# A change to a kernel

A Trainium2 kernel in raw Bass for eight cores. Each change is traced through the code before it is run; then its result is given, and at the end why.

## The inputs

From the reference program:

~~~python
D_MODEL = 2048
BATCH = 8
SEQ = 2048
DEPTH = 1
HEAD_DIM = 128
FOX_HEADS = 8
MOBA_HEADS = 4
MEM_HEADS = 4
FOX_W = FOX_HEADS * HEAD_DIM
MOBA_W = MOBA_HEADS * HEAD_DIM
MEM_W = MEM_HEADS * HEAD_DIM
MIX_W = FOX_W + MOBA_W + MEM_W
IN_W = 3 * FOX_W + FOX_HEADS + 3 * MOBA_W + MEM_W
D_FF = 5632
N_MEM = 256
FOX_Q_BLOCK = 128
MOBA_BLOCK = 256
MOBA_TOPK = 3
MOBA_Q_CHUNK = 32
REL_BUCKETS = 32
REL_MAX_DIST = 128
EPS = 1e-6
NEG = -1e30
kernel_name = "hymba_fox_moba_macaron_layer"
def setup_inputs(seed: int = 0) -> dict:
    key = jax.random.key(seed)
    ks = jax.random.split(key, 24)
    f32 = jnp.float32
    def nrm(k, shape, fan_in):
        return jax.random.normal(k, shape, f32) * (fan_in ** -0.5)
    def gain(k, shape):
        return 1.0 + 0.05 * jax.random.normal(k, shape, f32)
    L = DEPTH
    return {
        "x": jax.random.normal(ks[0], (BATCH, SEQ, D_MODEL), f32),
        "mem": jax.random.normal(ks[1], (BATCH, N_MEM, D_MODEL), f32),
        "ffn1_norm": gain(ks[2], (L, D_MODEL)),
        "ffn1_w1": nrm(ks[3], (L, D_MODEL, D_FF), D_MODEL),
        "ffn1_w3": nrm(ks[4], (L, D_MODEL, D_FF), D_MODEL),
        "ffn1_w2": nrm(ks[5], (L, D_FF, D_MODEL), D_FF),
        "mix_norm": gain(ks[6], (L, D_MODEL)),
        "mem_norm": gain(ks[7], (L, D_MODEL)),
        "w_in": nrm(ks[8], (L, D_MODEL, IN_W), D_MODEL),
        "b_forget": jax.random.uniform(ks[9], (L, FOX_HEADS), f32, 1.0, 3.0),
        "w_mem_kv": nrm(ks[10], (L, D_MODEL, 2 * MEM_W), D_MODEL),
        "fox_q_gain": gain(ks[11], (L, HEAD_DIM)),
        "fox_k_gain": gain(ks[12], (L, HEAD_DIM)),
        "moba_q_gain": gain(ks[13], (L, HEAD_DIM)),
        "moba_k_gain": gain(ks[14], (L, HEAD_DIM)),
        "mem_q_gain": gain(ks[15], (L, HEAD_DIM)),
        "mem_k_gain": gain(ks[16], (L, HEAD_DIM)),
        "w_out": nrm(ks[17], (L, MIX_W, D_MODEL), MIX_W),
        "ffn2_norm": gain(ks[18], (L, D_MODEL)),
        "ffn2_w1": nrm(ks[19], (L, D_MODEL, D_FF), D_MODEL),
        "ffn2_w3": nrm(ks[20], (L, D_MODEL, D_FF), D_MODEL),
        "ffn2_w2": nrm(ks[21], (L, D_FF, D_MODEL), D_FF),
        "rel_bias": 0.1 * jax.random.normal(ks[22], (REL_BUCKETS, MOBA_HEADS), f32),
    }
~~~

## The kernel

This version passes the check below. Parts that the changes do not touch are left out, as marked.

~~~python
import math
from contextlib import ExitStack
import numpy as np
import ml_dtypes
import concourse.bass as bass
import concourse.mybir as mybir
from concourse.bass_utils import run_bass_kernel_spmd
F32 = mybir.dt.float32
BF16 = mybir.dt.bfloat16
AF = mybir.ActivationFunctionType
ALU = mybir.AluOpType
AX = mybir.AxisListType
D = 2048
S = 2048
DFF = 5632
EPS = 1e-6
SCALE = 128 ** -0.5
RS = math.sqrt(128.0)
NEGB = -30000.0
GW = 256
GV = 384
C_FQ, C_FK, C_FV, C_FF, C_BQ, C_BK, C_BV, C_CQ = 0, 1024, 2048, 3072, 3080, 3592, 4104, 4616
BLOCKS = [(0, 7), (14, 7), (28, 8)]
CELL = 256
KB = 1024
class Sched:
    NAMES = ["pe", "act", "dve", "pool", "sp"]
    def __init__(self, nc, es):
        self.nc, self.es = nc, es
        self.ops = {n: [] for n in self.NAMES}
        self.reg = {}
        self.lw = {}
        self.rd = {}
        self.dsem = {}
        self.dcount = {}
    def sb(self, name, shape, dt, off):
        h = self.nc.alloc_sbuf_tensor_at(name, list(shape), dt, offset=ARENA + off)
        row = int(np.prod(shape[1:]))
        self.reg[h.name] = ("s", off, row, 2 if dt == BF16 else 4)
        return h
    def psum(self, i):
        h = self.es.enter_context(self.nc.psum_tensor("ps%d" % i, [128, 512], F32))
        self.reg[h.name] = ("p", i, 512, 4)
        return h
# ... lines 45 to 92 left out
    def op(self, eng, fn, R=(), W=()):
        ev = (eng, len(self.ops[eng]))
        deps = self._rec(eng, R, W, ev)
        self.ops[eng].append([fn, deps, None])
        return ev
    def dma(self, eng, out, in_, sem, R=None, W=None, add=False, after=None):
        if sem not in self.dsem:
            self.dsem[sem] = self.es.enter_context(self.nc.semaphore("d_" + sem))
            self.dcount[sem] = 0
        prev = self.dcount[sem]
        self.dcount[sem] += 16
        ev = ("D" + sem, self.dcount[sem])
        deps = self._rec("dma:" + sem, [in_] if R is None else R, [out] if W is None else W, ev)
        if prev:
            deps.append(("D" + sem, prev))
        if after is not None:
            deps.append(after)
        kw = {"accum_op": ALU.add} if add else {}
        self.ops[eng].append([lambda e, o=out, i=in_: e.dma_start(out=o, in_=i, **kw), deps, sem])
        return ev
    def replay(self, block):
# ... lines 114 to 119 left out
        csem = {n: self.es.enter_context(self.nc.semaphore("c_" + n)) for n in self.NAMES}
# ... lines 121 to 153 left out
        block.vector(lambda e: run(e, "dve"))
        block.gpsimd(lambda e: run(e, "pool"))
        block.sync(lambda e: run(e, "sp"))
ARENA = 8320
def t5_bucket_np(d):
    d = np.asarray(d)
    n = np.maximum(d, 0)
    nf = np.maximum(n, 1).astype(np.float32)
    large = 16 + (np.log(nf / np.float32(16)) / np.float32(math.log(128 / 16)) * np.float32(16)).astype(np.int32)
    large = np.minimum(large, 31)
    return np.where(n < 16, n, large)
# ... lines 165 to 199 left out
QK_PAIRS = []
# ... lines 201 to 204 left out
NP = len(QK_PAIRS)
def build():
    nc = bass.Bass("TRN2", target_bir_lowering=False, dynamic_dma_scratch_size=8192)
    def din(name, shape, dt=F32):
        return nc.dram_tensor(name, list(shape), dt, kind="ExternalInput").ap()
    def dscr(name, shape, dt):
        return nc.dram_tensor(name, list(shape), dt, kind="Internal").ap()
# ... lines 212 to 230 left out
    out = nc.dram_tensor("out", [2, 8, 128, 2048], F32, kind="ExternalOutput").ap()
# ... lines 232 to 240 left out
    with ExitStack() as es:
        K = Sched(nc, es)
        op, dma, sb = K.op, K.dma, K.sb
        XA = sb("XA", [128, 7, 8, 512], BF16, 0)
        XB = sb("XB", [128, 7, 8, 512], BF16, 56 * KB)
        wraw = [sb("wraw%d" % i, [128, 4096], BF16, (112 + 8 * i) * KB) for i in range(3)]
        wcmb = sb("wcmb", [128, 5120], BF16, 136 * KB)
        tmp = {n: sb("t_" + n, [128, 512], F32, (148 + 2 * i) * KB)
               for i, n in enumerate(["e3", "e4", "e14", "w", "c12", "c21", "s12", "s11"])}
        yst = [sb("yst%d" % i, [128, 4, 512], F32, (164 + 8 * i) * KB) for i in range(2)]
        xst = [sb("xst%d" % i, [128, 4, 512], F32, (180 + 8 * i) * KB) for i in range(2)]
        rb = [sb("rb%d" % i, [128, 512], F32, (196 + 2 * i) * KB) for i in range(2)]
        tb = [sb("tb%d" % i, [128, 512], BF16, (200 + i) * KB) for i in range(2)]
        sqs = [sb("sq%d" % i, [128, 512], BF16, (202 + i) * KB) for i in range(2)]
        o = 204 * KB
        CK = sb("CK", [128, 1024], BF16, o)
        CV = sb("CV", [128, 1024], BF16, o + 2 * KB)
# ... lines 258 to 267 left out
        ACB = [sb("acb%d" % i, [128, 512], BF16, o + 2304 + 1024 * i) for i in range(2)]
# ... lines 269 to 278 left out
        for i in range(8):
            K.reg[psb[i][:, 0:1].tensor.name] = ("p", i, 512, 4)
        def flat(h):
            return h.ap().rearrange("p a b -> p (a b)")
        deferred = []
        def defer(n, fn):
            deferred.append([n, fn])
        def tick():
            snap = list(deferred)
            deferred.clear()
            for d in snap:
                if d[0] <= 1:
                    d[1]()
                else:
                    d[0] -= 1
                    deferred.append(d)
        def drain():
            while deferred:
                tick()
        bg = []
        def bgstep():
            if bg:
                bg.pop(0)()
        def tt(o_, a, b, alu, eng="dve"):
            return op(eng, lambda e: e.tensor_tensor(out=o_, in0=a, in1=b, op=alu), R=[a, b], W=[o_])
        def stt(o_, a, s, b, op0, op1):
            R = [a, b] + ([s] if not isinstance(s, float) else [])
            return op("dve", lambda e: e.scalar_tensor_tensor(out=o_, in0=a, scalar=s, in1=b, op0=op0, op1=op1), R=R, W=[o_])
        def ts(o_, a, s, op0, eng="dve"):
            R = [a] + ([s] if not isinstance(s, float) else [])
            return op(eng, lambda e: e.tensor_scalar(out=o_, in0=a, scalar1=s, scalar2=None, op0=op0), R=R, W=[o_])
        def vcopy(o_, a, eng="dve"):
            return op(eng, lambda e: e.tensor_copy(out=o_, in_=a), R=[a], W=[o_])
        def vset(o_, v, eng="dve"):
            return op(eng, lambda e: e.memset(o_, v), W=[o_])
        def acopy(o_, a):
            return op("act", lambda e: e.copy(out=o_, in_=a), R=[a], W=[o_])
        def actf(o_, a, func, bias=None, scale=1.0):
            R = [a] + ([bias] if bias is not None else [])
            kw = {} if bias is None else {"bias": bias}
            return op("act", lambda e: e.activation(out=o_, in_=a, func=func, scale=scale, **kw), R=R, W=[o_])
        def mm(o_, l, r, start, stop, skip=False):
            return op("pe", lambda e: e.matmul(o_, l, r, start=start, stop=stop, skip_group_check=skip), R=[l, r], W=[o_])
        def transp(o_, i_, idn):
            return op("pe", lambda e: e.transpose(o_, i_, idn), R=[i_, idn], W=[o_])
        tasks = []
        def add(src, nk, tag=()):
            tasks.append((src, nk, list(tag)))
            return len(tasks) - 1
        def w_load(t, R=()):
            if t < len(tasks):
                src, nk, tag = tasks[t]
                R = list(R) + tag
                dma("pool", wraw[t % 3][:, 0:4 * nk * 128], src, "wraw%d" % (t % 3), R=list(R))
        def w_views(t):
            nk = tasks[t][1]
            raw = wraw[t % 3][:, 0:4 * nk * 128].rearrange("p (q c n) -> p q c n", q=4, c=nk)
            cmb = wcmb[:, 0:5 * nk * 128].rearrange("p (q c n) -> p q c n", q=5, c=nk)
            return raw, cmb
        def w_prep(t):
            if t >= len(tasks):
                return []
            n = tasks[t][1] * 128
            A11, A12, A21, A22 = [wraw[t % 3][:, i * n:(i + 1) * n] for i in range(4)]
            c = [wcmb[:, i * n:(i + 1) * n] for i in range(5)]
            return [lambda: tt(c[0], A11, A12, ALU.add),
                    lambda: tt(c[1], A11, A22, ALU.add),
                    lambda: tt(c[2], A21, A22, ALU.add),
                    lambda: tt(c[3], A21, A11, ALU.subtract),
                    lambda: tt(c[4], A12, A22, ALU.subtract)]
        qcount = [0]
        pend, hold = {}, [-1]
        def quad(t, X, d22, d11, a12, a21, a22, a11, last_use=True, o12=None, o21=None, fresh=False):
            raw, cmb = w_views(t)
            nk = tasks[t][1]
            s = qcount[0] % 2
            qcount[0] += 1
            Z, b22, b11, b21 = ps[3 * s][:, :], ps[3 * s + 1][:, :], ps[3 * s + 2][:, :], ps[6][:, :]
            own = pend.pop(t, [])
            nxt = w_prep(t + 1) if last_use else []
            def pr(l):
                if l:
                    l.pop(0)()
            L = {1: (cmb, 1), 2: (cmb, 2), 3: (raw, 0), 4: (raw, 3), 5: (cmb, 0), 6: (cmb, 3), 7: (cmb, 4)}
            def prod(i, bank, start):
                v, q = L[i]
                for k in range(nk):
                    mm(bank, v[:, q, k, :], X[:, i - 1, k, :], start and k == 0, k == nk - 1, skip=True)
                tick()
            e3, e4, e14, w, c12, c21 = (tmp[n][:, :] for n in ("e3", "e4", "e14", "w", "c12", "c21"))
            c12 = c12 if o12 is None else o12
            c21 = c21 if o21 is None else o21
            d22 = b22 if d22 is None else d22
            d11 = b11 if d11 is None else d11
            if fresh:
                prod(5, b11, True)
            prod(3, b22, True)
            acopy(e3, b22)
            pr(own)
            prod(4, Z, True)
            acopy(e4, Z)
            while own:
                pr(own)
            if last_use and t + 3 != hold[0]:
                w_load(t + 3)
            if not fresh:
                prod(5, b11, True)
            tt(c12, e3, b11, ALU.subtract)
            a12(c12)
            if fresh:
                prod(2, b21, True)
                tt(c21, b21, e4, ALU.add)
            prod(1, Z, False)
            acopy(e14, Z)
            bgstep()
            if not fresh:
                prod(2, b21, True)
                tt(c21, b21, e4, ALU.add)
            tt(w, e14, c21, ALU.subtract)
            a21(c21)
            pr(nxt)
            prod(6, b22, False)
            tt(d22, b22, w, ALU.add)
            a22(d22)
            pr(nxt)
            prod(7, b11, False)
            tt(d11, b11, e14, ALU.add)
            pr(nxt)
            a11(d11)
            if nxt:
                pend[t + 1] = nxt
        sqc = [0]
        def nextsq():
            sqc[0] += 1
            return sqs[sqc[0] % 2][:, :]
        def stat_mm(q, th, first, last):
            mm(ps[7][:, :], sumD[th], q, first, last, skip=True)
        lnr = rb[1][0:64, :]
        def stats_finish():
            actf(lnr, ps[7][0:64, :], AF.Ln, bias=sml[0:64, 0:1])
            actf(lnr, lnr, AF.Exp, scale=-0.5)
            def bc(i):
                mm(ps[6][:, :], cf[0:64, 192 + 128 * i:320 + 128 * i], lnr, True, True)
                acopy(rb[i][:, :], ps[6][:, :])
            defer(3, lambda: bc(0))
            defer(5, lambda: bc(1))
        def x_comb(X, c, B12, B21):
            B11, nB22 = X[:, 1, c, :], X[:, 4, c, :]
            tt(X[:, 2, c, :], B12, nB22, ALU.add)
            tt(X[:, 3, c, :], B21, B11, ALU.subtract)
            tt(X[:, 0, c, :], B11, nB22, ALU.subtract)
            tt(X[:, 5, c, :], B11, B12, ALU.add)
            tt(X[:, 6, c, :], B21, nB22, ALU.subtract)
        def x_tile(X, c, xt, ni):
            g0, g1 = gT[:, ni * 16 + c:ni * 16 + c + 1], gT[:, ni * 16 + 8 + c:ni * 16 + 9 + c]
            ng1 = ngT[:, ni * 16 + 8 + c:ni * 16 + 9 + c]
            stt(tb[0][:, :], xt[:, 1, :], g0, rb[1][:, :], ALU.mult, ALU.mult)
            stt(X[:, 4, c, :], xt[:, 3, :], ng1, rb[1][:, :], ALU.mult, ALU.mult)
            stt(X[:, 1, c, :], xt[:, 0, :], g0, rb[0][:, :], ALU.mult, ALU.mult)
            stt(tb[1][:, :], xt[:, 2, :], g1, rb[0][:, :], ALU.mult, ALU.mult)
            x_comb(X, c, tb[0][:, :], tb[1][:, :])
        def rt(tp, c):
            return [("R", tp, c, i) for i in range(4)]
        RING2, RING3, RING4 = [(2, xst[0]), (3, xst[1])], [(2, xst[0]), (3, xst[1]), (1, yst[1])], [(2, xst[0]), (3, xst[1]), (1, yst[1]), (0, yst[0])]
        def xst_load(src, tag, tp, c, ring):
            i, b = ring[c % len(ring)]
            dma("sp", flat(b), src[tp, c], "xst%d" % i, R=rt(tp, c) if tag == "R" else [])
        def conv():
            def g(o_, i_, tag, n, after):
                dma("pool", o_, i_, "cv%d" % (n % 4), R=[], W=[tag], after=after)
            l = [(wob[i], wo[i], ("wo", i)) for i in range(8)]
            l += [(wdb[i], wd[1][2][i], ("wd", i)) for i in range(8)]
            return [lambda after, a=a, n=n: g(*a, n, after) for n, a in enumerate(l)]
        def xchunks(src, tag, tp, use, ring=RING2):
            la = len(ring) - 1
            def f(c):
                def g():
                    if c < 8:
                        xst_load(src, tag, tp, c, ring)
                    if c >= la:
                        use(c - la, ring[(c - la) % len(ring)][1])
                return g
            return [f(c) for c in range(8 + la)]
        def xbuild(X, src, tag, tp, ni):
            return xchunks(src, tag, tp, lambda c, x: x_tile(X, c, x, ni))
        def xstats(src, tag, tp):
            def use(c, x):
                for i in range(4):
                    q, th = nextsq(), i % 2
                    first, last = (c == 0 and i == 0), (c == 7 and i >= 2)
                    def go(i=i, q=q, th=th, first=first, last=last):
                        actf(q, x[:, i, :], AF.Square)
                        defer(2, lambda: stat_mm(q, th, first, last))
                    if i < 2:
                        go()
                    else:
                        defer(2, go)
                if c == 7:
                    defer(6, stats_finish)
            return xchunks(src, tag, tp, use, RING4)
        noop = lambda: None
        def both(*f):
            return lambda: [g() for g in f]
        noop1 = lambda v: None
        hb = [sb("hb%d" % i, [128, 4, 512], BF16, (164 + 4 * i) * KB) for i in range(2)]
        def xstash(src, tag, tp, ni):
            def use(c, x):
                h = hb[c % 2]
                g0, g1 = gT[:, ni * 16 + c:ni * 16 + c + 1], gT[:, ni * 16 + 8 + c:ni * 16 + 9 + c]
                ng1 = ngT[:, ni * 16 + 8 + c:ni * 16 + 9 + c]
                for o_, i, g in ((0, 0, g0), (1, 3, ng1), (2, 1, g0), (3, 2, g1)):
                    stt(h[:, o_, :], x[:, i, :], g, rb[i % 2][:, :], ALU.mult, ALU.mult)
                dma("sp", Hs[tp, c // 4, :, :, c % 4, :], h[:, :, :], "hs%d" % (c % 2), W=[("H", tp, c)])
            return xchunks(src, tag, tp, use, RING3)
        def xfetch(X, tp):
            def load(h):
                for n, (lo, hi, st) in enumerate(((1, 5, 3), (5, 7, 1))):
                    o_ = X[:, lo:hi:st, 4 * h:4 * h + 4, :].rearrange("p a b c -> p a (b c)")
                    dma("sp", o_, Hs[tp, h, :, 2 * n:2 * n + 2, :, :].rearrange("p a b c -> p a (b c)"), "hx%d%d" % (h, n),
                        R=[("H", tp, 4 * h + i) for i in range(4)], W=[X[:, i, 4 * h:4 * h + 4, :] for i in range(lo, hi, st)])
            def ops(c):
                v = lambda i: X[:, i, c:c + 2, :]
                return [(2, 5, 4, ALU.add), (3, 6, 1, ALU.subtract), (0, 1, 4, ALU.subtract), (5, 1, 5, ALU.add), (6, 6, 4, ALU.subtract)], v
# ... lines 502 to 505 left out
            def f(k):
                def g():
                    if k < 2:
                        load(k)
                    else:
                        for _ in range(4 if k < 4 else 3):
                            todo.pop(0)()
                return g
# ... lines 514 to 522 left out
        A_P = list(range(9))
        B_P = list(range(9, NP))
        A1_P = [4, 5, 6, 7, 8, 0, 1, 2, 3]
        ft = {}
        for f in range(2):
            if f == 1:
                pt_a0 = [add(wp[p], 8) for p in A_P]
                pt_b = [add(wp[p], 8) for p in B_P]
                pt_a1 = [add(wp[p], 8) for p in A1_P]
                ot = [[add(wo[dp], 8) if h == 0 and dp < 2 else add(wob[dp], 8, [("wo", dp)]) for dp in range(8)] for h in range(2)]
                hold[0] = ot[0][2]
            for tp in range(2):
                for b, (base, nb) in enumerate(BLOCKS):
                    for i in range(nb):
                        for hf in range(2):
                            ft[f, tp, b, i, hf] = add(wu[f][base + hf * nb + i], 8)
                    for dp in range(8):
                        ft[f, tp, b, dp] = add(wdb[dp], nb, [("wd", dp)]) if f and b == 2 else add(wd[f][b][dp], nb)
        xs0 = [sb("xs0_%d" % c, [128, 4, 512], F32, (56 + 8 * c) * KB) for c in range(7)] + [xst[0]]
        def startup():
            for c in range(8):
                dma("sp", flat(xs0[c]), xr[0, c], "xs%d" % c, R=[])
            w_load(0, R=[xs0[6][:, 0, 0:1]])
            w_load(1, R=[xs0[7][:, 0, 0:1]])
            w_load(2, R=[xs0[7][:, 0, 0:1]])
            for c in range(8):
                for i in range(4):
                    q, th = nextsq(), i % 2
                    if i == 3:
                        tt(q, xs0[c][:, i, :], xs0[c][:, i, :], ALU.mult)
                    else:
                        actf(q, xs0[c][:, i, :], AF.Square)
                    stat_mm(q, th, c == 0 and i == 0, c == 7 and i >= 2)
            lx = yst[0][0:64, 0, :]
            actf(lx, ps[7][0:64, :], AF.Ln, bias=sml[0:64, 0:1])
            actf(lx, lx, AF.Exp, scale=-0.5)
            for i in (1, 0):
                mm(ps[5 + i][:, :], cf[0:64, 192 + 128 * i:320 + 128 * i], lx, True, True)
                (acopy if i == 0 else vcopy)(rb[i][:, :], ps[5 + i][:, :])
            X = XA
            def half(c, i, o_, g, r):
                stt(o_, xs0[c][:, i, :], g, rb[r][:, :], ALU.mult, ALU.mult)
# ... lines 565 to 579 left out
        def membg():
# ... lines 581 to 589 left out
            S = []
            def load0():
                dma("sp", oh[:, :], oh_d, "c6", R=[])
                dma("sp", negv[:, :], negv_d, "c7", R=[])
                dma("sp", rbt[:, :], relb, "c8", R=[])
                for h in range(2):
                    dma("sp", mT[:, 8 * h:8 * h + 8, :].rearrange("p a b -> p (a b)"), memT[:, 2048 * h:2048 * (h + 1)], "mT%d" % h, R=[])
            def gv():
                def go():
                    mm(ps[7][0:4, 0:GV], rbt[:, 0:4], oh[:, :], True, True)
                    stt(gvs[:, :], ps[7][0:4, 0:GV], RS, negv[:, :], ALU.mult, ALU.add)
                    dma("sp", gv2d, gvs[:, :], "c9", W=[("gv",)])
                defer(1, go)
            def kw(h):
                dma("pool", mkw[h % 2].ap().rearrange("p b c -> p (b c)"), wmk[:, h * 2048:(h + 1) * 2048], "mkw%d" % (h % 2), R=[])
            def sq(c4):
                for c in range(c4, c4 + 4):
                    q = nextsq()[:, 0:256]
                    def go(c=c, q=q):
                        actf(q, mT[:, c, :], AF.Square)
                        defer(1, lambda: mm(ps[7][:, 0:256], sumD[0], q, c == 0, c == 15, skip=True))
                    defer(1 + c - c4, go)
            def fin():
                l = rb[0][0:32, 256:512]
                actf(l, ps[7][0:32, 0:256], AF.Ln, bias=sml[0:32, 0:1])
                actf(l, l, AF.Exp, scale=-0.5)
                def bc():
                    mm(ps[7][:, 0:256], cf[0:32, 192:320], l, True, True)
                    acopy(rm, ps[7][:, 0:256])
                defer(2, bc)
            def norm(c4):
                for c in range(c4, c4 + 8):
                    stt(mn[:, c, :], mT[:, c, :], gT[:, 48 + c:49 + c], rm, ALU.mult, ALU.mult)
            def keys(h):
                def go():
                    p = ps[7][:, 0:256]
                    for k in range(16):
                        mm(p, mkw[h % 2][:, k, :], mn[:, k, :], k == 0, k == 15)
                    q = nextsq()[:, 0:256]
                    v = rb[0][:, 256:512]
                    acopy(v, p)
                    actf(q, v, AF.Square)
                    def st():
                        mm(ps[7][:, 0:256], onesdiv, q, True, True)
                        actf(r2, ps[7][:, 0:256], AF.Ln, bias=eps_c)
                        actf(r2, r2, AF.Exp, scale=-0.5)
                    defer(2, st)
                    defer(4, lambda: stt(CK[:, h * 256:(h + 1) * 256], v, gcol[:, 5:6], r2, ALU.mult, ALU.mult))
                    if h < 2:
                        kw(h + 2)
                defer(1, go)
            def vload():
                dma("pool", flat(mvw), wmv, "mvw", R=[])
            def vals(g):
                def go():
                    for k in range(16):
                        mm(ps[7][:, :], mn[:, k, g * 128:(g + 1) * 128], mvw[:, k, :], k == 0, k == 15)
                    acopy(CV[:, g * 512:(g + 1) * 512], ps[7][:, :])
                defer(1 + 2 * g, go)
            P = lambda f, *a: (lambda: f(*a))
            return [load0, gv, P(sq, 0), P(sq, 4), P(sq, 8), P(sq, 12), fin, both(P(kw, 0), P(kw, 1), P(norm, 0)), P(norm, 8),
                    both(vload, P(keys, 0)), P(keys, 1), P(keys, 2), P(keys, 3), both(P(vals, 0), P(vals, 1))]
        def ffn(f, tp, bg_up, bg_down, stats):
            for b, (base, nb) in enumerate(BLOCKS):
                for i in range(nb):
                    for hf in range(2):
                        if bg_up:
                            bg.append(bg_up.pop(0))
                        g0 = XB[:, 1, i, :] if hf == 0 else tb[1][:, :]
                        g1 = tb[0][:, :] if hf == 0 else XB[:, 4, i, :]
                        s12, s11, c21 = tmp["s12"][:, :], tmp["s11"][:, :], tmp["c21"][:, :]
                        def a22(v, g1=g1, sg=0.5 if hf == 0 else -0.5):
                            stt(g1, s12, sg, v, ALU.mult, ALU.mult)
                        def a11(v, g0=g0, hf=hf, i=i):
                            actf(s11, v, AF.Silu)
                            stt(g0, s11, 0.5, c21, ALU.mult, ALU.mult)
                            if hf == 1:
                                x_comb(XB, i, tb[0][:, :], tb[1][:, :])
                        quad(ft[f, tp, b, i, hf], XA, None, None, lambda v: actf(s12, v, AF.Silu), lambda v: None, a22, a11)
                if b == 2:
                    bg.extend(bg_down)
                tl = [ft[f, tp, b, dp] for dp in range(8)]
                dquads_sum(tl, XB, tp, xr if f == 0 and b == 0 else out, yst + xst, stats and b == 2, f == 1 and tp == 1 and b == 2, fresh=True)
        def dquads_mix(tl, X, tp):
            def yload(dp):
                dma("sp", yst[dp % 2][:, 1:3, :].rearrange("p a b -> p (a b)"), out[tp, dp, :, 512:1536], "yl%d" % (dp % 2), R=rt(tp, dp)[1:3])
            yload(0)
            for dp in range(8):
                y = yst[dp % 2]
                def acc(i, dp=dp, y=y):
                    def g(v):
                        tt(y[:, i, :], y[:, i, :], v, ALU.add)
                        if i == 2:
                            dma("sp", out[tp, dp, :, 512:1536], y[:, 1:3, :].rearrange("p a b -> p (a b)"), "ys%d" % (dp % 2), W=rt(tp, dp)[1:3])
                            if dp < 7:
                                yload(dp + 1)
                    return g
                quad(tl[dp], X, y[:, 3, :], y[:, 0, :], acc(1), acc(2), noop1, noop1)
                t03 = [rt(tp, dp)[0], rt(tp, dp)[3]]
                dma("pool", out[tp, dp].rearrange("p (a b) -> p a b", a=4)[:, 0:4:3, :], y[:, 0:4:3, :], "ysto%d" % (dp % 2),
                    R=[y[:, 0, :], y[:, 3, :]] + t03, W=t03, add=True)
        def dquads_sum(tl, X, tp, src, ring, stats, final=False, fresh=False):
            n = len(ring)
            def yload(dp):
                dma("sp", flat(ring[dp % n]), src[tp, dp], "yl%d" % (dp % n), R=rt(tp, dp))
            for dp in range(n - 1):
                yload(dp)
            for dp in range(8):
                y = ring[dp % n]
                def acc(i, dp=dp, y=y):
                    def g(v):
                        tt(y[:, i, :], y[:, i, :], v, ALU.add)
                        if stats:
                            q = nextsq()
                            actf(q, y[:, i, :], AF.Square)
                            first, last = dp == 0 and i == 1, dp == 7 and i in (3, 0)
                            defer(2, lambda: stat_mm(q, i % 2, first, last))
                        if final and dp == 7:
                            dma("sp", out[tp, dp, :, i * 512:(i + 1) * 512], y[:, i, :], "yf%d" % i, W=[rt(tp, dp)[i]])
                        elif i == 0:
                            dma("sp", out[tp, dp], flat(y), "ys%d" % (dp % n), W=rt(tp, dp))
                            if dp + n - 1 < 8:
                                yload(dp + n - 1)
                    return g
                quad(tl[dp], X, tmp["s12"][:, :], tmp["s11"][:, :], acc(1), acc(2), acc(3), acc(0), fresh=fresh and dp == 0)
            if stats:
                defer(4, stats_finish)
        hrb = [sb("hrb%d" % i, [128, 512], F32, (164 + 2 * i) * KB) for i in range(4)]
        hsq = [sb("hsq%d" % i, [128, 512], BF16, (160 + i) * KB) for i in range(4)]
        stg = [sb("stg%d" % i, [128, 512], BF16, (172 + i) * KB) for i in range(4)]
        qfs = [sb("qf%d" % i, [128, 512], F32, (178 + 2 * i) * KB) for i in range(4)]
        vtr = [[sb("vtr%d_%d" % (t, i), [128, 512], BF16, a * KB) for i, a in enumerate(l)]
               for t, l in enumerate(((176, 177, 178, 179), (44, 45, 46, 47)))]
        mrs = [sb("mrs%d" % i, [8, 512], BF16, (188 + i) * KB) for i in range(2)]
        gsm = [sb("gsm%d" % i, [128, 96], F32, 190 * KB + 512 * i) for i in range(4)]
        hnc, gic = [0], [0]
        def gating(m, n, qf, gi):
            gs = gsm[gi % 4]
            def A():
                for g in range(4):
                    mm(ps[7][:, g * 8:(g + 1) * 8], qf[:, g * 128:(g + 1) * 128], kmT[:, m * 8:(m + 1) * 8], True, True)
                tt(gs[:, 0:32], ps[7][:, 0:32], pastm[:, n * 32:(n + 1) * 32], ALU.add)
                for g in range(4):
                    own = 4 + 2 * n + g // 2
                    a, mx, sl = gs[:, g * 8:(g + 1) * 8], gs[:, 32 + g * 8:40 + g * 8], gs[:, 64 + g * 8:72 + g * 8]
                    op("dve", lambda e, a=a, mx=mx: e.max(out=mx, in_=a), R=[a], W=[mx])
                    th = gs[:, 32 + g * 8 + 2:32 + g * 8 + 3]
                    op("dve", lambda e, a=a, th=th, sl=sl: e.tensor_scalar(out=sl, in0=a, scalar1=th, scalar2=NEGB, op0=ALU.is_lt, op1=ALU.mult),
                       R=[a, th], W=[sl])
                    vset(gs[:, 64 + g * 8 + own:64 + g * 8 + own + 1], 0.0)
            def B():
                for g in range(4):
                    transp(ps[7][0:8, g * 128:(g + 1) * 128], gs[:, 64 + g * 8:72 + g * 8], identf)
                mr = mrs[gi % 2]
                acopy(mr[:, :], ps[7][0:8, :])
                dma("sp", MRs[m, :, n * 512:(n + 1) * 512], mr[:, :], "mrs%d" % (gi % 2), W=[("MR", m)])
            defer(2, A)
            defer(6, B)
        def head_out(v, spec, tp, th):
            co, gi, kind, h = spec
            tok = tp * 1024 + th * 512
            i = hnc[0]
            hnc[0] += 1
            st = stg[i % 4]
            if kind == "V":
                acopy(st[:, :], v)
                def trans():
                    for g in range(4):
                        transp(psb[7][:, g * 128:(g + 1) * 128], st[:, g * 128:(g + 1) * 128], identb)
                    vt = vtr[tp][i % 4]
                    acopy(vt[:, :], psb[7][:, 0:512])
                    dma("sp", Vs[h, :, tok:tok + 512], vt[:, :], "vst%d_%d" % (tp, i % 4), W=[("V", h)])
                defer(2, trans)
                return
            q, r = hsq[i % 4][:, :], hrb[i % 4][:, :]
            actf(q, v, AF.Square)
            def stat():
                mm(ps[7][:, :], onesdiv, q, True, True)
                actf(r, ps[7][:, :], AF.Ln, bias=eps_c)
                actf(r, r, AF.Exp, scale=-0.5)
            def norm():
                g = gcol[:, gi:gi + 1]
                stt(st[:, :], v, g, r, ALU.mult, ALU.mult)
                dma("sp", (QTs if kind == "Q" else KTs)[h, :, tok:tok + 512], st[:, :], "stg%d" % (i % 4), W=[(kind, h)])
                if kind == "K" and h >= 8:
                    ko = kmT[:, (h - 8) * 8 + tok // 256:(h - 8) * 8 + tok // 256 + 2]
                    si = st[:, :].rearrange("p (a b) -> p a b", a=2)
                    op("dve", lambda e: e.tensor_reduce(out=ko, in_=si, axis=AX.X, op=ALU.add), R=[st[:, :]], W=[ko])
                if kind == "Q" and 8 <= h < 12 and tp == 1:
                    qf = qfs[gic[0] % 4]
                    stt(qf[:, :], v, g, r, ALU.mult, ALU.mult)
                    gating(h - 8, th, qf, gic[0])
                    gic[0] += 1
            defer(2, stat)
            defer(4, norm)
        def pquad(t, p, tp, last_use):
            sa, sc = QK_PAIRS[p]
            quad(t, XA if tp == 0 else XB, None, None,
                 lambda v: head_out(v, sa, tp, 1), lambda v: head_out(v, sc, tp, 0),
                 lambda v: head_out(v, sc, tp, 1), lambda v: head_out(v, sa, tp, 0), last_use)
        def projection():
            bg.extend(xbuild(XB, out, "R", 1, 1))
            for t, p in zip(pt_a0, A_P):
                pquad(t, p, 0, True)
            fg = forget()
            for n, (t, p) in enumerate(zip(pt_b, B_P)):
                for tp in range(2):
                    if 2 * n + tp >= 2 * len(B_P) - 5:
                        bg.append(fg.pop(0))
                    pquad(t, p, tp, tp == 1)
            bg.extend(fg)
            for t, p in zip(pt_a1, A1_P):
                pquad(t, p, 1, True)
        def forget():
            wf32 = sb("wf32", [128, 128], F32, 178 * KB)
            wfs = sb("wfs", [128, 4, 64], BF16, 179 * KB)
            eb = sb("eb", [8, 512], F32, 186 * KB)
            SPT = sb("SPT", [8, S], F32, 188 * KB)
# ... lines 808 to 813 left out
            def prep():
                dma("sp", wf32[:, :], wff, "wff", R=[])
                vcopy(wfs[:, 0, :], wf32[:, 0:64])
                vcopy(wfs[:, 1, :], wf32[:, 64:128])
                tt(wfs[:, 2, :], wf32[:, 0:64], wf32[:, 64:128], ALU.add)
                ts(wfs[:, 3, :], wfs[:, 2, :], -1.0, ALU.mult)
            def gate(i):
                X = XA if i < 2 else XB
                terms = [(2, 1), (1, 3)] if i % 2 == 0 else [(0, 2), (3, 4)]
                def go():
                    p = ps[6][0:8, :]
                    for a, (wi, xi) in enumerate(terms):
                        for k in range(8):
                            mm(p, wfs[:, wi, k * 8:(k + 1) * 8], X[:, xi, k, :], a == 0 and k == 0, a == 1 and k == 7)
                    actf(eb[:, :], p, AF.Exp, bias=negb[0:8, :], scale=-1.0)
                    actf(SPT[:, i * 512:(i + 1) * 512], eb[:, :], AF.Ln, bias=sml[0:8, 1:2])
                return lambda: defer(2, go)
            def scan():
                op("dve", lambda e: e.tensor_tensor_scan(out=Cp[:, :], data0=onesr[:, :], data1=SPT[:, :], initial=0.0, op0=ALU.mult, op1=ALU.add),
                   R=[onesr[:, :], SPT[:, :]], W=[Cp[:, :]])
            def split(dst, rest, i, more):
                vcopy(dst[:, :], rest[:, :])
                dma("sp", cs3[i], dst[:, :], "cs%d" % i, W=[("cs", i)])
                if more:
                    tt(rest[:, :], rest[:, :], dst[:, :], ALU.subtract)
            def s1():
                ts(ctp[:, :], Cp[:, :], -RS, ALU.mult)
                split(hi, ctp, 0, True)
            return [both(prep, lambda: vset(onesr[:, :], 1.0, "pool")), gate(0), gate(1), gate(2), gate(3), noop, scan, s1,
                    lambda: split(mid, ctp, 1, True), lambda: split(lo, ctp, 2, False), first_loads]
        VR = [sb("av%d" % i, [128, 16, 128], BF16, a * KB) for i, a in enumerate((148, 152, 48))]
        CQ = [sb("cq%d" % i, [128, S], BF16, (156 + 4 * i) * KB) for i in range(2)]
        PT = [sb("pt%d" % i, [128, 512], BF16, (164 + i) * KB) for i in range(8)]
        RL = [sb("rl%d" % i, [128, 512], F32, (172 + 2 * i) * KB) for i in range(2)]
        ACC = [sb("acc%d" % i, [128, 512], F32, (176 + 2 * i) * KB) for i in range(2)]
        QR = [sb("aq%d" % i, [128, S], BF16, (180 + 4 * i) * KB) for i in range(2)]
        KR = [sb("ak%d" % i, [128, S], BF16, (188 + 4 * i) * KB) for i in range(2)]
        CC = [sb("ck%d" % i, [128, S], BF16, (196 + 4 * i) * KB) for i in range(2)]
        spare = 112 + 8 * (ot[0][2] % 3)
        QM = [sb("qm%d" % i, [128, S], BF16, a * KB) for i, a in enumerate((52, spare, spare + 4))]
        ob = [sb("ob%d" % i, [128, 512], BF16, (146 + i) * KB) for i in range(2)]
        Gm = sb("Gm", [128, 4 * GW], BF16, 0)
        esel = sb("esel", [128, 1024], BF16, 10 * KB)
        MR = [sb("am%d" % i, [128, 1024], BF16, (16 + 2 * i) * KB) for i in range(2)]
        def kind_of(h):
            return "fox" if h < 8 else ("moba" if h < 12 else "mem")
        HEADS = [8, 9, 10, 11, 0, 1, 2, 3, 4, 5, 6, 7]
        def loads(n):
# ... lines 862 to 873 left out
            else:
                d["m"] = MR[i]
                dma("sp", MR[i][0:8, :], MRs[h - 8], "am%d" % i, R=[("MR", h - 8)])
            dma("sp", flat(d["v"]), Vs[h], "av%d" % v, R=[("V", h)])
            return d
        def qm_load(h):
            i = (0, 1, 2, 1)[h - 12]
            dma("sp", QM[i][:, :], QTs[h], "qm%d" % i, R=[("Q", h)])
        first = {}
        def first_loads():
            for i in range(2):
                vset(MR[i][:, :], 0.0, "pool")
            qm_load(12)
            for h_ in range(4):
                dma("sp", Gm[:, h_ * GW:(h_ + 1) * GW], bass.AP(gv2d.tensor, h_ * GV, [[1, 128], [1, GW]]), "Gm%d" % h_, R=[("gv",)])
            dma("sp", esel[:, :], esel_d, "esel", R=[])
            first[0] = loads(0)
        def attention():
            last = (qcount[0] - 1) % 2
            SB = [3 - 3 * last, 4 - 3 * last, 5 - 3 * last, 7]
            OB = [3 * last, 3 * last + 1, 3 * last + 2]
# ... lines 895 to 903 left out
            for o_ in order:
# ... lines 905 to 908 left out
                groups.append(g)
                tiles.extend((g, j) for j in range(g["nk"]))
            head = {0: first.pop(0)}
            cv = conv()
            sums, fins, live = [], [], {"g": None, "free": -9}
            nacc, nrl = [0], [0]
            def c0_of(g, j):
                return max(0, 128 * (j - g["off"])) if g["kind"] != "mem" else 0
            def emit_S(x):
# ... lines 918 to 939 left out
                for n, (l, t, at, lo, hi) in enumerate(terms):
                    mm(ps[b][:, lo:hi], l, t[:, at:at + hi - lo], n == 0, n == len(terms) - 1, skip=True)
            def start(g):
                h, I = g["h"], g["I"]
# ... lines 944 to 946 left out
                elif I == 0:
                    if g["n"] == 0:
                        for i in range(2):
                            for t in (CQ[i], CC[i]):
                                vset(t[:, :], 0.0, "pool")
                            vset(CQ[i][32:35, :], -1.0)
                            vset(CC[i][0:3, :], 1.0)
# ... lines 954 to 957 left out
            def finish(g, s):
                rl = RL[nrl[0] % 2][:, :]
                nrl[0] += 1
                def ln():
                    actf(rl, bl[:, :], AF.Ln)
                    live["free"] = -9
                def ex():
                    actf(rl, rl, AF.Exp, scale=-1.0)
                    out_(g, rl)
                    g["done"] = True
                live["free"] = 1 << 30
                fins.append((s + 3, ln))
                fins.append((s + 4, ex))
            def out_(g, rl):
                h, I, bo = g["h"], g["I"], g["bo"]
                X, c = (XA if I < 2 else XB), h % 8
                if h >= 8:
                    if I % 2 == 0:
# ... lines 976 to 982 left out
                    tt(o2, bo[:, :], rl, ALU.mult)
                    B11, nB22, B21 = X[:, 1, c, :], X[:, 4, c, :], X[:, 3, c, :]
                    tt(X[:, 2, c, :], o2, nB22, ALU.add)
                    tt(X[:, 0, c, :], B11, nB22, ALU.subtract)
                    tt(X[:, 5, c, :], B11, o2, ALU.add)
                    tt(X[:, 6, c, :], B21, nB22, ALU.subtract)
                    tt(B21, B21, B11, ALU.subtract)
            def run_sums(s):
                while sums:
                    at, g, fn, end = sums[0]
                    if s < at or (g is not live["g"] and s < live["free"]):
                        return
                    sums.pop(0)
                    live["g"] = g
                    fn()
                    if end:
                        finish(g, s)
            def run_fins(s):
                while fins and fins[0][0] <= s:
                    fins.pop(0)[1]()
            def body(x):
                g, j = tiles[x]
                b, c0, off = SB[x % 4], c0_of(g, j), g["off"]
                pt, bo = PT[x % 8], g["bo"]
                if j == 0:
                    assert g["i"] < 3 or groups[g["i"] - 3]["done"]
                assert x < 8 or all(f[0] > x - 7 for f in sums)
                actf(pt[:, c0:512], ps[b][:, c0:512], AF.Exp, scale=SCALE)
                if g["kind"] == "mem":
                    a = j * 512 + (g["h"] - 12) * 128
                    vl = CV[:, a:a + 128]
                else:
                    vl = head[g["n"]]["v"][:, j, :]
                live["pv"] = mm(bo[:, c0:512], vl, pt[:, c0:512], j == 0, j == g["nk"] - 1, skip=True)
                if j < off:
                    if j == 1:
                        g["acc"] = ACC[nacc[0] % 2]
                        g["acb"] = ACB[nacc[0] % 2]
                        nacc[0] += 1
                        tt(g["acc"][:, :], PT[(x - 1) % 8][:, :], pt[:, :], ALU.add)
                    elif j > 1:
                        tt(g["acc"][:, :], g["acc"][:, :], pt[:, :], ALU.add)
                    if j == off - 1:
                        vcopy(g["acb"][:, :], g["acc"][:, :])
                else:
                    end = j == g["nk"] - 1
                    sums.append((x + 1, g, lambda: mm(bl[:, c0:512], onesb, pt[:, c0:512], j == off, end and not off, skip=True), end and not off))
                    if end and off:
                        sums.append((x + 1, g, lambda: mm(bl[:, :], onesb, g["acb"][:, :], False, True, skip=True), True))
            later = []
            N = len(tiles)
            for x in range(3):
                emit_S(x)
            drain()
            for x in range(N + 8):
                if x + 3 < N:
                    emit_S(x + 3)
                if x < N:
                    body(x)
                run_fins(x)
                run_sums(x)
                now = [f for n, f in later if n <= 1]
                later[:] = [(n - 1, f) for n, f in later if n > 1]
                for f in now:
                    f()
            assert not sums and not fins
            assert not cv
        def outproj():
            w_load(ot[0][2])
            dquads_sum(ot[0], XA, 0, out, yst + xst, True)
            b = xbuild(XA, out, "R", 0, 2)
            bg.extend(b[:7] + [lambda: (b[7](), b[8]())])
            dquads_mix(ot[1], XB, 1)
        def sched(*lists):
            q = [[] for _ in range(44)]
            for first, inc, steps in lists:
                for i, f in enumerate(steps):
                    q[first + i * inc].append(f)
            return [lambda v=v: [f() for f in v] for v in q]
        startup()
        ffn(0, 0, sched((0, 1, membg()), (14, 1, xstats(xr, "X", 1)), (30, 1, xstash(xr, "X", 1, 0))), xfetch(XA, 1), False)
        ffn(0, 1, sched((1, 1, xstats(out, "R", 0)), (30, 1, xstash(out, "R", 0, 1))), xfetch(XA, 0), True)
        projection()
        attention()
        outproj()
        ffn(1, 0, sched((1, 1, xstats(out, "R", 1)), (30, 1, xstash(out, "R", 1, 2))), xfetch(XA, 1), False)
        ffn(1, 1, [], [], False)
        drain()
        block = es.enter_context(nc.Block())
        K.replay(block)
    return nc
_CONSTS = None
def tile_up(w1, w3):
    a = w1.reshape(2, 8, 128, -1, 128).transpose(3, 2, 0, 1, 4)
    b = w3.reshape(2, 8, 128, -1, 128).transpose(3, 2, 0, 1, 4)
    return np.ascontiguousarray(np.concatenate([a, b], axis=2)).reshape(a.shape[0], 128, 4096)
def tile_down(w, base, nb):
    v = w[base * 128:(base + 2 * nb) * 128].reshape(2, nb, 128, 2, 8, 128)
    return np.ascontiguousarray(v.transpose(4, 2, 3, 0, 1, 5)).reshape(8, 128, 4 * nb * 128)
def make_in_maps(inputs, n_cores=8):
    global _CONSTS
    if _CONSTS is None:
        _CONSTS = host_consts()
    ca, cb, cf, esel, oh, negv = _CONSTS
    f = lambda a: np.ascontiguousarray(np.asarray(a, dtype=np.float32))
    norms = np.stack([f(inputs["ffn1_norm"])[0], f(inputs["mix_norm"])[0], f(inputs["ffn2_norm"])[0], f(inputs["mem_norm"])[0]], axis=0)
    normsT = norms.reshape(4, 16, 128).transpose(2, 0, 1).reshape(128, 64)
    gains = np.stack([f(inputs[k])[0] for k in ("fox_q_gain", "fox_k_gain", "moba_q_gain", "moba_k_gain", "mem_q_gain", "mem_k_gain")], axis=1)
    w_in = f(inputs["w_in"])[0]
    wpt = []
    for pr in QK_PAIRS:
        wpt.append(tile_up(w_in[:, pr[0][0]:pr[0][0] + 128], w_in[:, pr[1][0]:pr[1][0] + 128])[0])
    mkv = f(inputs["w_mem_kv"])[0]
    shared = {
        "wp": np.stack(wpt), "wo": tile_down(f(inputs["w_out"])[0], 0, 8),
        "wff": np.ascontiguousarray(w_in[:, C_FF:C_FF + 8].reshape(16, 128, 8).transpose(1, 0, 2)).reshape(128, 128),
        "wmk": np.ascontiguousarray(mkv[:, 0:512].reshape(16, 128, 4, 128).transpose(1, 2, 0, 3)).reshape(128, 8192),
        "wmv": np.ascontiguousarray(mkv[:, 512:1024].reshape(16, 128, 512).transpose(1, 0, 2)).reshape(128, 8192),
        "normsT": np.ascontiguousarray(normsT), "gains": np.ascontiguousarray(gains),
        "b_forget": f(inputs["b_forget"]).reshape(8, 1), "rel_bias": f(inputs["rel_bias"]),
        "ca": ca, "cb": cb, "cf": cf, "esel": esel, "oh": oh, "negv": negv,
    }
    for i, n in enumerate(("ffn1", "ffn2")):
        shared["wu%d" % i] = tile_up(f(inputs[n + "_w1"])[0], f(inputs[n + "_w3"])[0])
        w2 = f(inputs[n + "_w2"])[0]
        for b, (base, nb) in enumerate(BLOCKS):
            shared["wd%d_%d" % (i, b)] = tile_down(w2, base, nb)
    xs = f(inputs["x"])
    ms = f(inputs["mem"])
    maps = []
    for c in range(n_cores):
        m = dict(shared)
        m["xr"] = np.ascontiguousarray(xs[c].reshape(2, 2, 512, 2, 8, 128).transpose(0, 4, 5, 3, 1, 2)).reshape(2, 8, 128, 2048)
        m["memT"] = np.ascontiguousarray(ms[c].reshape(256, 16, 128).transpose(2, 1, 0)).reshape(128, 4096)
        maps.append(m)
    return maps
def finish_out(o):
    v = np.asarray(o, dtype=np.float32).reshape(2, 8, 128, 2, 2, 512)
    return np.ascontiguousarray(v.transpose(0, 4, 5, 3, 1, 2)).reshape(S, D)
_NC = None
def kernel(**inputs):
    global _NC
    if _NC is None:
        _NC = build()
    maps = make_in_maps(inputs, 8)
    res = run_bass_kernel_spmd(_NC, maps, core_ids=list(range(8)))
    return np.stack([finish_out(r["out"]) for r in res.results], axis=0)
~~~

## The check

Each version is built for the chip and then run in the instruction-level simulator with its race detector on. The run must end, and the outputs must be finite and agree with the reference within bounds. A version can fail by a data race, a semaphore race, a deadlock, NaN or inf, wrong values, a read of memory that it has not written, or a refusal by the build. The simulator fills memory that was never written with NaN and refuses most reads of bytes that still belong to an earlier tile.

## Change 1, to the kernel above

~~~diff
--- before.py
+++ after.py
@@ -670,26 +670,14 @@
                     bg.extend(bg_down)
                 tl = [ft[f, tp, b, dp] for dp in range(8)]
                 dquads_sum(tl, XB, tp, xr if f == 0 and b == 0 else out, yst + xst, stats and b == 2, f == 1 and tp == 1 and b == 2, fresh=True)
-        def dquads_mix(tl, X, tp):
-            def yload(dp):
-                dma("sp", yst[dp % 2][:, 1:3, :].rearrange("p a b -> p (a b)"), out[tp, dp, :, 512:1536], "yl%d" % (dp % 2), R=rt(tp, dp)[1:3])
-            yload(0)
+        def dquads_acc(tl, X, tp):
             for dp in range(8):
                 y = yst[dp % 2]
-                def acc(i, dp=dp, y=y):
-                    def g(v):
-                        tt(y[:, i, :], y[:, i, :], v, ALU.add)
-                        if i == 2:
-                            dma("sp", out[tp, dp, :, 512:1536], y[:, 1:3, :].rearrange("p a b -> p (a b)"), "ys%d" % (dp % 2), W=rt(tp, dp)[1:3])
-                            if dp < 7:
-                                yload(dp + 1)
-                    return g
-                quad(tl[dp], X, y[:, 3, :], y[:, 0, :], acc(1), acc(2), noop1, noop1)
-                t03 = [rt(tp, dp)[0], rt(tp, dp)[3]]
-                dma("pool", out[tp, dp].rearrange("p (a b) -> p a b", a=4)[:, 0:4:3, :], y[:, 0:4:3, :], "ysto%d" % (dp % 2),
-                    R=[y[:, 0, :], y[:, 3, :]] + t03, W=t03, add=True)
+                quad(tl[dp], X, y[:, 3, :], y[:, 0, :], noop1, noop1, noop1, noop1, o12=y[:, 1, :], o21=y[:, 2, :])
+                dma("pool", out[tp, dp], flat(y), "ysto%d" % (dp % 2), R=[flat(y)] + rt(tp, dp), W=rt(tp, dp), add=True)
         def dquads_sum(tl, X, tp, src, ring, stats, final=False, fresh=False):
             n = len(ring)
+            sq4 = [sqs[0][:, :], sqs[1][:, :], tb[0][:, :], tb[1][:, :]]
             def yload(dp):
                 dma("sp", flat(ring[dp % n]), src[tp, dp], "yl%d" % (dp % n), R=rt(tp, dp))
             for dp in range(n - 1):
@@ -700,10 +688,10 @@
                     def g(v):
                         tt(y[:, i, :], y[:, i, :], v, ALU.add)
                         if stats:
-                            q = nextsq()
+                            q = sq4[(1, 2, 3, 0).index(i)]
                             actf(q, y[:, i, :], AF.Square)
                             first, last = dp == 0 and i == 1, dp == 7 and i in (3, 0)
-                            defer(2, lambda: stat_mm(q, i % 2, first, last))
+                            defer(4, lambda: stat_mm(q, i % 2, first, last))
                         if final and dp == 7:
                             dma("sp", out[tp, dp, :, i * 512:(i + 1) * 512], y[:, i, :], "yf%d" % i, W=[rt(tp, dp)[i]])
                         elif i == 0:
@@ -713,7 +701,7 @@
                     return g
                 quad(tl[dp], X, tmp["s12"][:, :], tmp["s11"][:, :], acc(1), acc(2), acc(3), acc(0), fresh=fresh and dp == 0)
             if stats:
-                defer(4, stats_finish)
+                defer(6, stats_finish)
         hrb = [sb("hrb%d" % i, [128, 512], F32, (164 + 2 * i) * KB) for i in range(4)]
         hsq = [sb("hsq%d" % i, [128, 512], BF16, (160 + i) * KB) for i in range(4)]
         stg = [sb("stg%d" % i, [128, 512], BF16, (172 + i) * KB) for i in range(4)]
@@ -1050,9 +1038,11 @@
         def outproj():
             w_load(ot[0][2])
             dquads_sum(ot[0], XA, 0, out, yst + xst, True)
-            b = xbuild(XA, out, "R", 0, 2)
-            bg.extend(b[:7] + [lambda: (b[7](), b[8]())])
-            dquads_mix(ot[1], XB, 1)
+            x3 = sb("x3", [128, 4, 512], F32, 156 * KB)
+            b = xchunks(out, "R", 0, lambda c, x: x_tile(XA, c, x, 2), [(2, xst[0]), (3, xst[1]), (4, x3)])
+            b[0]()
+            bg.extend(b[1:8] + [lambda: (b[8](), b[9]())])
+            dquads_acc(ot[1], XB, 1)
         def sched(*lists):
             q = [[] for _ in range(44)]
             for first, inc, steps in lists:
~~~

### Trace

1. The diff, in order.
 - `dquads_mix` becomes `dquads_acc`. The `yl`/`ys` traffic for rows 1 and 2 goes. `o12=y[:, 1, :]` and `o21=y[:, 2, :]` go to `quad`, and one pool DMA with `add=True` moves all 2048 columns on `ysto0/1`.
 - `dquads_sum` gets `sq4`: `sqs[0]`, `sqs[1]`, `tb[0]`, `tb[1]`.
 - Its squares use a slot per `i`, and `stat_mm` is deferred by 4 ticks instead of 2.
 - `stats_finish` is deferred by 6 instead of 4. It reads PSUM bank 7.
 - `outproj` adds `x3` at 156 KB, a three-buffer ring with semaphore `xst4`, `b[0]()` at once, then 8 background steps.

2. `dquads_acc`. In `quad`, `tt(c12, e3, b11, ...)` now writes `y[:, 1, :]`, and `tt(c21, b21, e4, ...)` writes `y[:, 2, :]`. Then `tt(w, e14, c21, ...)` reads row 2. `d22` is row 3 and `d11` is row 0. All four rows are F32 in SBUF and written before the DMA is recorded with `R=[flat(y)] + rt(tp, dp)`. At dp=2, `yst[0]` is rewritten; the recorded DMA read of dp=0 is the hazard that `_rec` (left out) has to cover, as for every other buffer. The accumulate is issued from GpSimd, the queue that the Trainium skill's DMA page requires for it. Each dp names its own tile of `out`, so no two accumulates meet on the same bytes. The value added is the product quadrant, and `out` holds the residual. This is the same sum as before.

3. `x3` at 156 KB with 8 KB covers 156..164 KB. `tmp` is at 148+2i, so c12 (156), c21 (158), s12 (160) and s11 (162) are covered exactly. `dquads_acc` replaces c12 and c21 and passes `d22`/`d11` from `y`, so no ot[1] quad touches the four. e3, e4, e14 and w end at 156. `yst[0]` starts at 164. No overlap in use.

4. The ring in `outproj`: 3 buffers, `la` = 2, 10 chunks. `b[0]` loads c=0 before quad 0. `b[1]` (quad 0) loads c=1. `b[2]` (quad 1) loads c=2 into `x3` and uses c=0. `b[7]` (quad 6) loads c=7 and uses c=5. Quad 7 runs `b[8]` and `b[9]`, uses c=6 and 7. All 8 tiles are built into `XA`, whose ot[0] readers are already recorded.

5. Are the `sq4` slots overwritten before the deferred matmul reads them? A non-fresh quad has 7 ticks, after products 3, 4, 5, 1, 2, 6, 7. acc(1) comes after tick 3, acc(2) after 5, acc(3) after 6, acc(0) after 7. An entry with n=4 runs at the fourth later tick: 7, 9, 10, 11. Each slot is rewritten a whole quad later (10, 12, 13, 14). For dp=7, tick 11 is tick 4 of the following quad, inside `prod(1)`, which stands before `bgstep()`. So `x_tile`'s writes to `tb` come after all four matmuls. The slots hold.

6. Are `rb[0]` and `rb[1]` ready for the first `x_tile`? With dp=7 on ticks 1..7, `defer(6, stats_finish)` runs at tick 13. Its `bc(0)` follows at 16 and `bc(1)` at 18. Tick 18 is tick 4 of the second following quad. Its `bgstep()` comes next and is the first use in both `outproj` (b[2]) and `projection` (second chunk, `la` = 1). Recorded in time, with no tick to spare. `ps[6]` is written at ticks 16 and 18, before product 2 of that quad restarts it at its own tick 5.

7. Who else writes bank 7 between tick 11 and tick 13? After `outproj`'s ot[0] come the ot[1] quads with `noop1` callbacks, and the background is `x_tile` only. Nobody there.

8. After `ffn(0, 1, ..., True)` comes `projection()` with no `drain()`. Its first quad occupies ticks 8..14. Products 3, 4, 5 are ticks 8, 9, 10, and then `a12` runs `head_out(v, sa, tp, 1)`. For a V head this does `defer(2, trans)`, otherwise `defer(2, stat)`. Either runs at tick 12. `trans` writes `psb[7]`, which `K.reg` maps to bank 7, and `stat` does `mm(ps[7][:, :], onesdiv, q, True, True)`. `stats_finish` reads `ps[7][0:64, :]` only at tick 13. Before the change it ran at tick 11, ahead of both. Now it reads the head's data instead of the token sums.

9. Does an ordering line close this? Dependencies are made from recording order, so the recorded order is statistics, head write, then Ln. The Ln is ordered after the wrong writer. That is not a race but a wrong operand, on every run.

10. What value does it read? `QK_PAIRS` is left out. The printed buffers narrow it: `vtr[1]` lies at 44..47 KB, inside `XA` plane 5 (40..48 KB). In the B_P loop `pquad` alternates tp 0 and 1, so a V head with tp=1 there would overwrite `XA` before the next pair's tp=0 quad. All 12 V heads are therefore in A_P, 12 of its 18 slots. `A1_P` puts pairs 0..3 last, after `first_loads` needs V of head 8 around its sixth quad, which suits fox V heads in pairs 0..3.
 - With V first, `trans` puts bf16 pairs over the first 1024 bytes of each partition of bank 7. Read as F32, about half are negative. `actf(lnr, ..., AF.Ln, ...)` of a negative value gives NaN. `lnr` spreads through `bc` into `rb`, then `x_tile` into `XB` and all of the tp=1 half.
 - With Q or K first, the bank holds a positive head mean square of half 1, so `rb` is finite but wrong for both halves. Q and K are renormalised, but V and the forget gate carry the error.

11. Other `stats=True` places: only that call and `outproj`. `xstats` keeps its own `defer(6, stats_finish)` and runs against up quads, which do not write bank 7. Untouched.

12. Weighing. The accumulating DMA, `x3`, the ring and the `sq4` slots all close. The late `stats_finish` meets the first projection quad's write to bank 7 at tick 12, a certain fault. The form depends on the first pair: NaN from bf16 bits under Ln if it starts with a V head, which the placement of `vtr` makes more likely, otherwise finite wrong values, perhaps small. The forecast is a failure, with NaN as the first sign and wrong values as the second candidate.

Verdict before the run: it produces NaN or inf (chance of passing: 9 in 100).

### Result

The version produced NaN or inf.

~~~text
NonfiniteError: dt.float32@ps7_set:[[512, 64], [1, 512]]_acted has 8212 nan elements, 25.06103515625%
~~~

## Trying a fix

Step 8 found it, and step 10 gave the NaN branch. The message's `ps7` view, 64 partitions by 512, has 8212 NaN: about half of the 16384 words that bf16 transposes cover. The Ln must be recorded at tick 11, behind the last `stat_mm` and ahead of tick 12.

~~~diff
--- before.py
+++ after.py
@@ -702,5 +702,5 @@
                 quad(tl[dp], X, tmp["s12"][:, :], tmp["s11"][:, :], acc(1), acc(2), acc(3), acc(0), fresh=fresh and dp == 0)
             if stats:
-                defer(6, stats_finish)
+                defer(4, stats_finish)
         hrb = [sb("hrb%d" % i, [128, 512], F32, (164 + 2 * i) * KB) for i in range(4)]
         hsq = [sb("hsq%d" % i, [128, 512], BF16, (160 + i) * KB) for i in range(4)]
~~~

With 4, `stats_finish` runs at tick 11. The final `stat_mm`, also due then, was deferred first, so it is recorded first; the head's write to bank 7 follows at tick 12. The two `bc` calls return to ticks 14 and 16, before the first `x_tile`. The four square slots keep their distance of 4. The remaining risk is a fault in the accumulating DMA or the `x3` ring that the NaN hid; both traced clean, so a pass is likely. Chance of passing: 90 in 100.

The patched version passed the check.

The pass confirms the recorded order: statistics, Ln, then the head's write. The patch cures the fault; of the change it takes back only the longer delay of `stats_finish`. It was not run on a chip. "must be recorded at tick 11" is too strict: with `defer(5, stats_finish)` it would fire at tick 12, still ahead of the head's entry, which is appended later (not run). `outproj` shares the mended line.

## Why change 1 failed

The deciding rule comes from the code: `defer(n, ...)` fires on the n-th later tick, entries due on one tick fire in list order, and a read of bank 7 takes, word by word, what was last recorded there before it. `projection()` follows without `drain()`, so the count alone decides whether the Ln comes ahead of the head's write: with 4 or 5 it does, with 6 it does not. A chip would be harmed too: the recorded order itself feeds transposed V data to the normalisation.

The trace in hindsight. The forecast was right. Step 8 decided it: tick 12 for the head, tick 13 for `stats_finish`, tick 11 before the change; all three recount. One false phrase there: "reads the head's data instead of the token sums". With a V head that holds for 256 of 512 columns; the rest still hold sums, because `trans` writes only 512 bf16 elements, 1024 of the bank's 2048 bytes, in each partition. Step 10 already limits it to the first 1024 bytes.

Step 10 inferred the first pair from buffer placement, as `QK_PAIRS` is left out. Its "All 12 V heads are therefore in A_P" does not follow: a V head in the last pair of `B_P` would write plane 5 of `XA` only after that loop's last tp=0 quad. The 25.06 percent settles that doubt in favour of a V head. Step 2 left row reuse to the unprinted `_rec`. That the Ln waits for the head's write, as step 9 says, also rests on `_rec` and on the unprinted part of `replay`. The patched version keeps `dquads_acc`, `x3` and `sq4`, and passes, so no second fault showed.

To carry over. When a deferred read of a shared buffer, here a PSUM bank, is delayed, count ticks past the end of its own loop into the next phase, and compare with that phase's first write to the same bytes, deferred or not.
